# A change to a kernel

A Trainium2 kernel in raw Bass. Each change is traced through the code before it is run; then its result is given, and at the end why.

## The inputs

From the reference program:

~~~python
D_MODEL = 1024
BATCH = 1
SEQ = 512
DEPTH = 2
CTX_LEN = 256
GRID_W = 64
D_MIX = D_MODEL
ML_HEADS = 4
ML_DV = D_MIX // (2 * ML_HEADS)
ML_DK = ML_DV // 2
ML_CHUNK = 64
CONV_W = 5
NA_HEADS = 8
NA_DH = (D_MIX - ML_HEADS * ML_DV) // NA_HEADS
NA_WIN_H = 8
NA_WIN_W = 16
NA_QB = 16
NA_BAND_W = 2 * NA_WIN_W
ROPE_BASE = 10000.0
PEER_HEADS = 8
PEER_NKEYS = 128
PEER_EXPERTS = PEER_NKEYS * PEER_NKEYS
PEER_TOPK = 16
PEER_DKEY = 256
PEER_TB = 128
N_MOD = 6
ML_QK_W = 2 * ML_HEADS * ML_DK
ML_V_W = ML_HEADS * ML_DV
ML_G_W = 4 * ML_HEADS
NA_W = NA_HEADS * NA_DH
D_IN = ML_QK_W + 2 * ML_V_W + ML_G_W + 3 * NA_W
DEEPNORM_ALPHA = (2.0 * DEPTH) ** 0.25
DEEPNORM_BETA = (8.0 * DEPTH) ** -0.25
LN_EPS = 1e-5
kernel_name = 'hybrid_mlstm_natten_peer_dit'
_drawn_inputs = setup_inputs
def setup_inputs(seed: int = 0) -> dict:
    key = jax.random.key(seed)
    ks = jax.random.split(key, 20)
    f32 = jnp.float32
    def nrm(k, shape, scale):
        return scale * jax.random.normal(k, shape, f32)
    L = DEPTH
    gate_base = jnp.repeat(jnp.array([0.0, 3.0, 0.0, 3.0], f32), ML_HEADS)
    return {
        'x': nrm(ks[0], (BATCH, SEQ, D_MODEL), 1.0),
        'c': nrm(ks[1], (BATCH, D_MODEL), 1.0),
        'ctx': nrm(ks[2], (BATCH, CTX_LEN, D_MODEL), 1.0),
        'c_ctx': nrm(ks[3], (D_MODEL,), 1.0),
        'ada_w': nrm(ks[4], (L, D_MODEL, N_MOD * D_MODEL), D_MODEL ** -0.5),
        'ada_b': nrm(ks[5], (L, N_MOD * D_MODEL), 0.02),
        'w_in': nrm(ks[6], (L, D_MODEL, D_IN), D_MODEL ** -0.5),
        'b_gate': gate_base + nrm(ks[7], (L, ML_G_W), 0.1),
        'conv_w': nrm(ks[8], (L, CONV_W, ML_QK_W), CONV_W ** -0.5),
        'ml_norm_w': 1.0 + nrm(ks[9], (L, ML_V_W), 0.1),
        'na_rpb': nrm(ks[10], (L, NA_HEADS, 2 * NA_WIN_H - 1, 2 * NA_WIN_W - 1), 0.1),
        'w_out': nrm(ks[11], (L, D_MIX, D_MODEL), DEEPNORM_BETA * D_MIX ** -0.5),
        'ln1_w': 1.0 + nrm(ks[12], (L, D_MODEL), 0.1),
        'ln1_b': nrm(ks[13], (L, D_MODEL), 0.02),
        'peer_wq': nrm(ks[14], (L, D_MODEL, PEER_HEADS * PEER_DKEY), D_MODEL ** -0.5),
        'peer_keys': nrm(ks[15], (L, PEER_HEADS, 2, PEER_NKEYS, PEER_DKEY // 2), (PEER_DKEY // 2) ** -0.5),
        'peer_up': nrm(ks[16], (L, PEER_EXPERTS, D_MODEL), D_MODEL ** -0.5),
        'peer_down': nrm(ks[17], (L, PEER_EXPERTS, D_MODEL), DEEPNORM_BETA),
        'ln2_w': 1.0 + nrm(ks[18], (L, D_MODEL), 0.1),
        'ln2_b': nrm(ks[19], (L, D_MODEL), 0.02),
    }
def setup_inputs(seed=0):
    import zlib
    import numpy as np
    out = dict(_drawn_inputs(seed))
    spreads = {}
    factors = {'na_rpb': 4.967}
    for name, (base, spread) in spreads.items():
        noise = np.random.default_rng([zlib.crc32(name.encode()), seed]).standard_normal(out[name].shape)
        drawn = base * np.exp(spread * noise) if base else spread * noise
        out[name] = jnp.asarray(drawn.astype(out[name].dtype))
    for name, factor in factors.items():
        out[name] = (out[name] * factor).astype(out[name].dtype)
    return out
~~~

## The kernel

This version passes the check below. Parts that the changes do not touch are left out, as marked.

~~~python
from contextlib import ExitStack
import numpy as np
import concourse.bass as bass
# ... lines 4 to 9 stand in the diff
P = 128
D = 1024
KD = D // P
L = 2
CTX, SEQ = 256, 512
NT, NCT = (CTX + SEQ) // P, CTX // P
T = CTX + SEQ
GRID_W = 64
ROWS = SEQ // GRID_W
MLH, DV, DK = 4, 128, 64
NAH, DH = 8, 64
QB, BAND, WIN = 16, 32, 16
NBAND = GRID_W // QB
BAND_LO = [min(max(b * QB - WIN // 2, 0), GRID_W - BAND) for b in range(NBAND)]
LOC = ROWS * BAND
N_MOD = 6
SH1, SC1, G1, SH2, SC2, G2 = range(N_MOD)
D_IN = 3088
COL_ML, COL_V, COL_O, COL_G, COL_NQ, COL_NK, COL_NV = 0, 512, 1024, 1536, 1552, 2064, 2576
PH, NKEY, TOPK = 8, 128, 16
NEXP = NKEY * NKEY
ALPHA = (2.0 * L) ** 0.25
EPS = 1e-5
# ... lines 33 to 39 stand in the diff
    c[:, C_ID:C_ID + P] = np.eye(P)
    for m in range(P):
# ... lines 42 to 48 left out
    for b in range(NBAND):
# ... lines 50 to 53 left out
        c[:, C_MASK + b * LOC:C_MASK + (b + 1) * LOC] = np.tile(np.where(ok, 0.0, MASKED), (1, ROWS))
# ... lines 55 to 61 left out
    def __init__(self, eng, sem, token=None):
        self.eng, self.sem, self.token, self.n = eng, sem, token, 0
    def link(self, ins):
        self.n += 1
        ins.then_inc(self.sem, 1)
        self.eng.wait_ge(self.sem, self.n)
        return ins
    def restart(self):
        self.eng.sem_inc(self.token, 1)
        self.eng.sem_clear(self.sem)
        self.n = 0
def proj_jobs(l):
    q_ctx = l < L - 1
# ... lines 75 to 110 left out
def b_sources(j):
    return list(range(j, NCT)) if j < NCT else [0, 1] + list(range(j, NT))
def b_len(i, t0):
# ... lines 114 to 124 stand in the diff
    return max(n for n, j in enumerate(jobs) if j[0] == kind) + 1
# ... lines 126 to 128 left out
def ordinals(jobs):
    count, out = {"v": 0, "a": 0}, []
    for j in jobs:
# ... lines 132 to 148 stand in the diff
        iota = CN[:, C_IOTA:C_IOTA + TOPK]
        class Region:
            def __init__(self, at=0):
                self.at = at
            def __call__(self, *shape):
                n = int(np.prod(shape))
                v = arena[:, self.at:self.at + n]
                self.at += n
                assert self.at <= ARENA_W, self.at
                if len(shape) == 2:
                    return v.rearrange("p (a b) -> p a b", a=shape[0])
                if len(shape) == 3:
                    return v.rearrange("p (a b c) -> p a b c", a=shape[0], b=shape[1])
                return v
# ... lines 163 to 182 left out
        wtok_at = r.at
        wtok = r(2, KD, 512)
# ... lines 185 to 190 stand in the diff
        assert r.at <= sigo_at + NT * 512
        r = Region(vml_at)
        cvs = r(2, 776)
        rt = r(2, 512)
# ... lines 195 to 201 left out
        H = r(NT, 512)
# ... lines 203 to 210 left out
        WD = r(2, N_BLK)
        biasb = r(2, 4, LOC)
        prob = r(2, 512)
        probT = r(2, 512)
# ... lines 215 to 220 stand in the diff
        ln1r = r(2, D)
        tmp = r(2, D)
        lns = r(2, 2, 6)
# ... lines 224 to 254 stand in the diff
        gsum = r(PH)
        dots = r(TOPK)
        acts = r(TOPK)
# ... lines 258 to 263 stand in the diff
            if name not in sems:
                sems[name] = ctx.enter_context(nc.semaphore(name))
            return sems[name]
        barrier = sem("stage_barrier")
        bar_n = {}
        def meet(e, who):
            bar_n[who] = bar_n.get(who, 0) + 1
            e.drain()
            e.sem_inc(barrier, 1)
            e.wait_ge(barrier, 5 * bar_n[who])
            e.sem_inc(sem("stage_passed"), 1)
        def reset(e, who, scope, ch=None):
            if who == "dve":
                for name, x in sems.items():
                    if name.startswith(scope):
                        ins = e.sem_clear(x)
                ch.link(ins)
            meet(e, who)
# ... lines 282 to 285 left out
        def _(e):
            e.dma_start(sT[:], cT).then_inc(sem("c_loaded"), 16)
            e.dma_start(adab[0:2, :], ada_b.rearrange("(o l) n -> o (l n)", o=1).to_broadcast([2, L * N_MOD * D])).then_inc(sem("adab_loaded"), 16)
            for n in range(24):
                if n >= 3:
# ... lines 291 to 297 stand in the diff
                e.dma_start(mod_d[l], mod_v[0:2, l, :]).then_inc(sem("mod_stored"), 16)
            e.wait_ge(sem("mod_stored"), 16 * L)
            e.wait_ge(sem("x_loaded"), 16)
            e.wait_ge(sem("const_loaded"), 16)
            meet(e, "sp")
            for l in range(L):
                jobs = proj_jobs(l)
# ... lines 305 to 310 stand in the diff
                    col = (COL_V, COL_O, COL_NV)[n]
# ... lines 312 to 322 left out
                e.wait_ge(sem("L.proj_mm"), last_job(jobs, "X"))
# ... lines 324 to 327 left out
                e.dma_start(nwrow, ml_norm_w[l:l + 1, :].to_broadcast([P, 512])).then_inc(sem("L.nw_loaded"), 16)
                for h in range(MLH):
                    if h >= 2:
# ... lines 331 to 336 stand in the diff
                    e.dma_start(biasb[:, n % 2], bias[l, n // 2][:, 4 * (n % 2):4 * (n % 2) + 4, :]).then_inc(sem(f"L.bias_loaded{n % 2}"), 16)
                meet(e, "sp")
                e.dma_start(wo[:], w_out[l].rearrange("(k p) n -> p k n", p=P)).then_inc(sem("L.wo_loaded"), 16)
                for cnd in range(2):
# ... lines 341 to 358 stand in the diff
        @block.tensor
        def _(e):
            e.wait_ge(sem("silu_c"), 1)
            for n in range(24):
                e.wait_ge(sem(f"adaw_loaded{n % 3}"), 16 * (n // 3 + 1))
                if n >= 4:
                    e.wait_ge(sem("mod_row"), n - 3)
                for k in range(KD):
                    mm = e.matmul(ps[n % 4][0:2, :], sT[:, k, :], adaw[:, n % 3, k, :], start=(k == 0), stop=(k == KD - 1))
                mm.then_inc(sem("mod_mm"), 1)
            e.wait_ge(sem("mod_row"), 24)
            e.wait_ge(sem("const_loaded"), 16)
            for l in range(L):
                for c in range(N_MOD * KD):
                    mm = e.transpose(ps[4 + l][:, 2 * c:2 * c + 2], mod_v[0:2, l, c * P:(c + 1) * P], ident[0:2, 0:2])
                mm.then_inc(sem("modcol_t"), 1)
            e.wait_ge(sem("x_loaded"), 16)
            meet(e, "pe")
            for l in range(L):
# ... lines 378 to 505 left out
                for t in range(t0, NT):
# ... lines 507 to 509 left out
                    for hf in range(2):
                        for k in range(KD):
                            mm = e.matmul(ps[2 * (m % 4) + hf][:], mixT[:, k, t * P:(t + 1) * P], wo[:, k, hf * 512:(hf + 1) * 512],
# ... lines 513 to 577 stand in the diff
            ch = Chain(e, sem("act_chain"))
# ... lines 579 to 581 left out
            for l in range(L):
                q_ctx = l < L - 1
                t0 = 0 if q_ctx else NCT
                jobs = proj_jobs(l)
                n_conv = [0]
                def silu(c):
# ... lines 588 to 590 left out
                    if q_ctx or c >= 2:
                        e.activation(mlqk[:, c, 0:CTX], cvs[:, c % 2, 0:CTX], ACT.Silu).then_inc(sem("L.silu_ctx"), 1)
                    e.activation(ysil[:, c % 2, :], cvs[:, c % 2, 260:772], ACT.Silu).then_inc(sem("L.silu_done"), 1)
# ... lines 594 to 658 left out
                for n in range(len(att) + 1):
# ... lines 660 to 667 left out
                    if n >= 1:
# ... lines 669 to 673 left out
                        e.activation(probT[:, m % 2, a0:512], ps[2 + m % 2][:, a0:512], ACT.Copy).then_inc(sem("L.pT_ready"), 1)
                meet(e, "act")
                for t in range(t0, NT):
# ... lines 677 to 728 stand in the diff
            e.memset(epsc[:], EPS).then_inc(sem("eps_set"), 1)
            meet(e, "pool")
            for l in range(L):
                q_ctx = l < L - 1
# ... lines 733 to 737 left out
                for n in range(2 * NBAND):
# ... lines 739 to 741 left out
                    lat = uT[:, :, CTX:T].rearrange("p k (r w) -> p k r w", w=GRID_W)
# ... lines 743 to 770 stand in the diff
            ch = Chain(e, sem("dve_chain"))
            lc = Chain(e, sem("dve_loop_chain"), sem("dve_restarts"))
            e.wait_ge(sem("adab_loaded"), 16)
            for n in range(24):
                e.wait_ge(sem("mod_mm"), n + 1)
                one = 1.0 if (n % 12) // 2 in (SC1, SC2) else 0.0
                e.scalar_tensor_tensor(out=modrow[0:2, n * 512:(n + 1) * 512], in0=ps[n % 4][0:2, :], scalar=one,
                                       in1=adab[0:2, n * 512:(n + 1) * 512], op0=ALU.add, op1=ALU.add).then_inc(sem("mod_row"), 1)
# ... lines 779 to 782 left out
            for l in range(L):
                q_ctx = l < L - 1
# ... lines 785 to 823 left out
                for n, (kind, i, part, ev) in enumerate(jobs):
# ... lines 825 to 832 left out
                    bank = ps[n % 8]
                    width = SEQ if part == "x" else CTX
# ... lines 835 to 838 left out
                    if kind == "T":
                        ins = e.tensor_scalar(uT[:, i, tc], bank[:, 0:width], modcol[:, l, SC1 * KD + i, 1:2], modcol[:, l, SH1 * KD + i, 1:2], ALU.mult, ALU.add)
                    elif kind == "X":
# ... lines 842 to 849 stand in the diff
                        continue
# ... lines 851 to 967 left out
                for t in range(t0, NT):
# ... lines 969 to 979 left out
                    e.bn_aggr(mv, lns[:, 0].rearrange("p a b -> p (a b)")).then_inc(sem("L.var1"), 1)
# ... lines 981 to 983 left out
                    ch.link(e.tensor_scalar(w, w, mv[:, 0:1], sd[:, 1:2], ALU.subtract, ALU.mult))
# ... lines 985 to 998 stand in the diff
                        yield
                        for hf in range(2):
                            e.max_index(ti[:, hf, 0:8], tv[:, hf, 0:8], S[hf])
# ... lines 1002 to 1010 stand in the diff
                        lc.link(e.max(tv[:, 1, 8:16], sc[:, 1, :]))
# ... lines 1012 to 1038 left out
                            lc.link(e.tensor_reduce(e1[:, hf, :], o3, AX.X, ALU.add))
                            yield
# ... lines 1041 to 1068 stand in the diff
                                stage_index(un + 1, k // RING)
                            for _ in range(2):
                                next(steps, None)
# ... lines 1072 to 1120 stand in the diff
    from concourse import mybir as _mybir
    from concourse.bass_utils import run_bass_kernel_spmd as _run
    nc = _bacc.Bacc("TRN2", target_bir_lowering=False, num_devices=1)
    arrays = {}
    def inp(name, a):
        a = _np.ascontiguousarray(a)
        arrays[f"in_{name}"] = a
        return nc.dram_tensor(f"in_{name}", a.shape, _mybir.dt.from_np(a.dtype), kind="ExternalInput").ap()
# ... lines 1129 to 1134 left out
    row = k[None] // BAND - q[:, None] // QB + ROWS - 1
# ... lines 1136 to 1140 left out
    args = [
# ... lines 1142 to 1148 left out
        inp("ml_norm_w", i["ml_norm_w"]),
# ... lines 1150 to 1156 stand in the diff
        nc.dram_tensor("mod_rows", (L, 2, N_MOD * D), _mybir.dt.float32).ap(),
# ... lines 1158 to 1163 left out
~~~

## The check

Each version is built for the chip and then run in the instruction-level simulator with its race detector on. The run must end, and the outputs must be finite and agree with the reference within bounds. A version can fail by a data race, a semaphore race, a deadlock, NaN or inf, wrong values, a read of memory that it has not written, or a refusal by the build. The simulator fills memory that was never written with NaN and refuses most reads of bytes that still belong to an earlier tile.

## Change 1, to the kernel above

~~~diff
--- before.py
+++ after.py
@@ -4,6 +4,7 @@
 from concourse import mybir
 F32 = mybir.dt.float32
 U32 = mybir.dt.uint32
+BF16 = mybir.dt.bfloat16
 ALU = mybir.AluOpType
 ACT = mybir.ActivationFunctionType
 AX = mybir.AxisListType
@@ -33,7 +34,7 @@
 LOWEST = -3.0e38
 MASKED = -1.0e30
 RING = 8
-C_ID, C_ROT, C_TRI, C_IOTA, C_MASK, C_COS, C_SIN, C_END = 0, 128, 256, 512, 528, 1552, 2064, 2576
+C_ID, C_ROT, C_TRI, C_IOTA, C_KEEP, C_MASK, C_COS, C_SIN, C_END = 0, 128, 256, 512, 528, 528, 1552, 2064, 2576
 def shape_constants():
     c = np.zeros((P, C_END), np.float32)
     p = np.arange(P)
@@ -114,11 +115,8 @@
     if i < NCT:
         return SEQ + ((i + 1) * P if t0 == 0 else 0)
     return (i - 1) * P
-def segments(l):
-    return [(0, 0, NCT), (1, NCT, NT)] if l < L - 1 else [(1, NCT, NT)]
-def units_before(l, sg):
-    every = [(a, b) for a in range(L) for b in range(len(segments(a)))]
-    return PH * sum(segments(a)[b][2] - segments(a)[b][1] for a, b in every[:every.index((l, sg))])
+def tile_spans(l):
+    return [(0, 1), (1, 2), (2, NT - 1), (NT - 1, NT)] if l < L - 1 else [(0, NT - NCT - 1), (NT - NCT - 1, NT - NCT)]
 def attention_jobs(l):
     return [(b, h) for b in range(NBAND + (NCT if l < L - 1 else 0)) for h in range(NAH)]
 def last_job(jobs, kind):
@@ -132,17 +130,17 @@
         count[j[3]] += 1
         out.append(count[j[3]])
     return out
-def build(nc, xin, cT, consts, ada_w, ada_b, w_in, wg, bg, convw, ml_norm_w, bias, w_out, ln1, wq, keysT,
+def build(nc, xin, cT, consts, ada_w, ada_b, w_in, wg, bg, convw, ml_norm_w, bias, w_out, ln1, wqT, keysT,
           updown, ln2, mod_d, negm_d, out):
     with ExitStack() as ctx:
         def sb(name, shape, dt=F32):
             return ctx.enter_context(nc.sbuf_tensor(name, shape, dt))
         X = sb("X", [P, NT, D])
-        CN = sb("CN", [P, C_END])
+        CN = sb("CN", [P, C_KEEP])
         modcol = sb("modcol", [P, L, N_MOD * KD, 2])
         sT = sb("sT", [P, KD, 2])
         epsc = sb("epsc", [P, 1])
-        ARENA_W = 43800
+        ARENA_W = 45900
         arena = sb("arena", [P, ARENA_W])
         ident = CN[:, C_ID:C_ID + P]
         rot = CN[:, C_ROT:C_ROT + P]
@@ -185,6 +183,8 @@
         wgs = r(KD, 16)
         convs = r(4, 5)
         bgs = r(2)
+        cosr = r(SEQ)
+        sinr = r(SEQ)
         r = Region(sigo_at)
         raw = r(2, 776)
         ysil = r(2, 512)
@@ -215,6 +215,7 @@
         nmax = r(2)
         rsum = r(2)
         rinv = r(2)
+        masks = r(NBAND, LOC)
         r = Region()
         wo = r(KD, D)
         g1r = r(2, D)
@@ -224,31 +225,30 @@
         mv = r(2)
         sd = r(2)
         r = Region()
-        qT = r(2 * PH, T)
-        peer_top = r.at
-        puT = r(KD, T)
-        wqs = r(3, KD, P)
-        r = Region(peer_top)
+        wk = r(KD, 2 * PH * NKEY)
+        wk_flat = wk.rearrange("p k n -> p (k n)")
+        wq_at = r.at
         ring = r(RING, 2 * D)
-        keys = r(2 * PH, NKEY)
+        keys_at = r.at
         u = r(D)
+        u_next = r(D)
+        uTs = r(KD, P)
         sc2r, sh2r, g2r = r(D), r(D), r(D)
         ln2r = r(2, D)
         junk = r(D)
-        prod = r(2, D)
+        prod = junk.bitcast(BF16).rearrange("p (a d) -> p a d", a=2)
         diag = r(2, P)
-        qs = r(2, P)
         zero = r(P)
         idx16 = r(TOPK).bitcast(U32)
         sc = r(2, NKEY)
+        cand2 = sc.rearrange("p a b -> p (a b)")
         tv = r(2, TOPK)
         ti = r(2, TOPK).bitcast(U32)
         cand = r(256)
-        cand2 = r(256)
+        oh = cand
         tt = r(TOPK)
         pos = r(TOPK).bitcast(U32)
         hilo = r(2, TOPK).bitcast(U32)
-        oh = r(256)
         e1 = r(2, TOPK)
         eidx_all = r((NT + 1) * PH * TOPK).bitcast(U32)
         gate_all = r((NT + 1) * PH * TOPK)
@@ -258,6 +258,8 @@
         lns2 = r(2, 6)
         mv2 = r(2)
         sd2 = r(2)
+        wqs = Region(wq_at)(2 * PH, D)
+        keys = Region(keys_at)(2 * PH, NKEY)
         ps = [ctx.enter_context(nc.psum_tensor(f"ps{i}", [P, 512], F32)) for i in range(8)]
         sems = {}
         def sem(name):
@@ -291,7 +293,7 @@
                     e.wait_ge(sem("mod_mm"), n - 2)
                 e.dma_start(adaw[:, n % 3], ada_w[n // 12].rearrange("(k p) n -> p k n", p=P)[:, :, (n % 12) * 512:(n % 12 + 1) * 512]).then_inc(sem(f"adaw_loaded{n % 3}"), 16)
                 if n == 2:
-                    e.dma_start(CN[:], consts).then_inc(sem("const_loaded"), 16)
+                    e.dma_start(CN[:], consts[:, 0:C_KEEP]).then_inc(sem("const_loaded"), 16)
                     e.dma_start(X[:], xin.rearrange("(t p) d -> p t d", p=P)).then_inc(sem("x_loaded"), 16)
             e.wait_ge(sem("mod_row"), 24)
             for l in range(L):
@@ -305,6 +307,8 @@
                 e.dma_start(wgs[:], wg[l]).then_inc(sem("L.small_loaded"), 16)
                 e.dma_start(bgs[0:8, :], bg[l]).then_inc(sem("L.small_loaded"), 16)
                 e.dma_start(convs[:], convw[l]).then_inc(sem("L.small_loaded"), 16)
+                e.dma_start(cosr, consts[:, C_COS:C_COS + SEQ]).then_inc(sem("L.rotary_loaded"), 16)
+                e.dma_start(sinr, consts[:, C_SIN:C_SIN + SEQ]).then_inc(sem("L.rotary_loaded"), 16)
                 wv = w_in[l].rearrange("(k p) n -> p k n", p=P)
                 chunks = [COL_ML + c * P for c in range(4)] + [COL_NQ + c * P for c in range(4)] + [COL_NK + c * P for c in range(4)]
                 def load_tok(n):
@@ -331,6 +335,7 @@
                         e.wait_ge(sem("L.arg_ready"), (h - 1) * NT)
                     for d in range(2):
                         e.dma_start(negm[:, h % 2, d, :], negm_d[l, d, h:h + 1, :].to_broadcast([P, T])).then_inc(sem(f"L.negm_loaded{h % 2}"), 16)
+                e.dma_start(masks.rearrange("p a b -> p (a b)"), consts[:, C_MASK:C_MASK + NBAND * LOC]).then_inc(sem("L.masks_loaded"), 16)
                 for n in range(2 * NBAND):
                     if n >= 2:
                         e.wait_ge(sem("L.bias_used"), 4 * (n - 1))
@@ -341,18 +346,24 @@
                     e.dma_start(g1r[:, cnd], mod_d[l, cnd:cnd + 1, G1 * D:(G1 + 1) * D].to_broadcast([P, D])).then_inc(sem("L.row1_loaded"), 16)
                 e.dma_start(ln1r[:].rearrange("p a b -> p (a b)"), ln1[l:l + 1, :].to_broadcast([P, 2 * D])).then_inc(sem("L.row1_loaded"), 16)
                 meet(e, "sp")
-                for n in range(2 * PH):
-                    if n >= 3:
-                        e.wait_ge(sem("L.q_mm"), (n - 2) * (2 if l < L - 1 else 1))
-                    e.dma_start(wqs[:, n % 3], wq[l].rearrange("(k p) n -> p k n", p=P)[:, :, n * P:(n + 1) * P]).then_inc(sem(f"L.wq_loaded{n % 3}"), 16)
+                e.dma_start(keys[:], keysT[l]).then_inc(sem("L.keys_loaded"), 16)
+                for c in range(2 * PH):
+                    e.dma_start(wqs[:, c, :], wqT[l, c * P:(c + 1) * P, :]).then_inc(sem(f"L.wq_loaded{c % 4}"), 16)
+                cnd = 0 if l < L - 1 else 1
+                def mod_row(dst, cnd, v, name):
+                    e.dma_start(dst, mod_d[l, cnd:cnd + 1, v * D:(v + 1) * D].to_broadcast([P, D])).then_inc(sem(name), 16)
+                mod_row(sc2r, cnd, SC2, "L.row2_loaded")
+                mod_row(sh2r, cnd, SH2, "L.row2_loaded")
+                mod_row(g2r, cnd, G2, "L.row2_loaded")
+                e.dma_start(ln2r[:].rearrange("p a b -> p (a b)"), ln2[l:l + 1, :].to_broadcast([P, 2 * D])).then_inc(sem("L.row2_loaded"), 16)
                 meet(e, "sp")
-                for sg, (cnd, t0, t1) in enumerate(segments(l)):
-                    e.dma_start(keys[:], keysT[l]).then_inc(sem("S.row2_loaded"), 16)
-                    for row, v in ((sc2r, SC2), (sh2r, SH2), (g2r, G2)):
-                        e.dma_start(row, mod_d[l, cnd:cnd + 1, v * D:(v + 1) * D].to_broadcast([P, D])).then_inc(sem("S.row2_loaded"), 16)
-                    e.dma_start(ln2r[:].rearrange("p a b -> p (a b)"), ln2[l:l + 1, :].to_broadcast([P, 2 * D])).then_inc(sem("S.row2_loaded"), 16)
-                    meet(e, "sp")
-                    reset(e, "sp", "S.")
+                if l < L - 1:
+                    e.wait_ge(sem("L.u_ready"), NCT)
+                    mod_row(sc2r, 1, SC2, "L.u_rows_changed")
+                    mod_row(sh2r, 1, SH2, "L.u_rows_changed")
+                    e.wait_ge(sem("L.acc_free"), NCT + 1)
+                    mod_row(g2r, 1, G2, "L.g_row_changed")
+                meet(e, "sp")
                 reset(e, "sp", "L.")
             e.dma_start(out[0].rearrange("(t p) d -> p t d", p=P), X[:, NCT:NT, :]).then_inc(sem("out_stored"), 16)
             e.wait_ge(sem("out_stored"), 16)
@@ -513,65 +524,66 @@
                                           start=(k == 0), stop=(k == KD - 1))
                     mm.then_inc(sem("L.y_ready"), 1)
                 meet(e, "pe")
-                n = 0
-                for k in range(KD):
-                    for part in range(0 if q_ctx else 1, 2):
-                        if n >= 8:
-                            e.wait_ge(sem("L.pu_evac"), n - 7)
-                        for a, t in enumerate(range(NCT) if part == 0 else range(NCT, NT)):
-                            mm = e.transpose(ps[n % 8][:, a * P:(a + 1) * P], X[:, t, k * P:(k + 1) * P], ident)
-                        mm.then_inc(sem("L.pu_mm"), 1)
-                        n += 1
-                e.wait_ge(sem("L.pu_evac"), n)
-                m = 0
-                for c in range(2 * PH):
-                    e.wait_ge(sem(f"L.wq_loaded{c % 3}"), 16 * (c // 3 + 1))
-                    for part in range(0 if q_ctx else 1, 2):
-                        if m >= 8:
-                            e.wait_ge(sem("L.q_evac"), m - 7)
-                        cols, width = (slice(0, CTX), CTX) if part == 0 else (slice(CTX, T), SEQ)
-                        for k in range(KD):
-                            mm = e.matmul(ps[m % 8][:, 0:width], wqs[:, c % 3, k, :], puT[:, k, cols], start=(k == 0), stop=(k == KD - 1))
-                        mm.then_inc(sem("L.q_mm"), 1)
-                        m += 1
+                e.wait_ge(sem("L.keys_loaded"), 16)
+                for n in range(4 * PH):
+                    c, j = n // 2, n % 2
+                    if j == 0:
+                        e.wait_ge(sem(f"L.wq_loaded{c % 4}"), 16 * (c // 4 + 1))
+                    if n >= 8:
+                        e.wait_ge(sem(f"L.wk_evac_{'av'[j]}"), (n - 8) // 2 + 1)
+                    for k in range(4):
+                        mm = e.matmul(ps[n % 8][:, k * P:(k + 1) * P], wqs[:, c, (4 * j + k) * P:(4 * j + k + 1) * P], keys[:, c, :], start=True, stop=True)
+                    mm.then_inc(sem("L.wk_mm"), 1)
                 meet(e, "pe")
-                for sg, (cnd, ta, tb) in enumerate(segments(l)):
-                    nt = tb - ta
-                    keys_flat = keys[:].rearrange("p a b -> p (a b)")
-                    def key_scores(unit, h):
-                        e.wait_ge(sem("S.qs_ready"), unit + 1)
-                        e.sem_inc(sem("S.pe_token"), 1)
-                        e.wait_ge(sem("S.route_read"), unit + 1)
-                        for hf in range(2):
-                            mm = e.matmul(ps[2][:, hf * NKEY:(hf + 1) * NKEY], qs[:, hf, :], keys_flat[:, bass.ds((2 * h + hf) * NKEY, NKEY)], start=True, stop=True)
-                        mm.then_inc(sem("S.key_mm"), 1)
-                    def weigh(n, k):
-                        e.wait_ge(sem("S.diag_ready"), n + (k + 1))
-                        for hf in range(2):
-                            mm = e.matmul(ps[hf][:], diag[:, k % 2, :], ring[:, k % RING, D + hf * 512:D + (hf + 1) * 512],
-                                          start=False, stop=False, skip_group_check=True)
-                        mm.then_inc(sem("S.slot_done"), 1)
-                    def tile(t, route):
-                        e.wait_ge(sem("S.acc_free"), t + 1)
-                        for hf in range(2):
-                            e.matmul(ps[hf][:], zero, CN[:, C_COS:C_COS + 512], start=True, stop=False, skip_group_check=True)
-                        with e.Fori(0, PH) as h:
-                            if route:
-                                key_scores(t * PH + h + PH, h)
-                            for k in range(TOPK):
-                                weigh(t * (PH * TOPK) + h * TOPK, k)
-                        for hf in range(2):
-                            mm = e.matmul(ps[hf][:], zero, CN[:, C_COS:C_COS + 512], start=False, stop=True, skip_group_check=True)
-                        mm.then_inc(sem("S.acc_ready"), 1)
-                    e.wait_ge(sem("S.row2_loaded"), 80)
-                    e.wait_ge(sem("S.zero_set"), 2)
+                nt = NT - t0
+                def turn_u(t):
+                    e.wait_ge(sem("L.u_ready"), t + 1)
+                    for k in range(KD):
+                        mm = e.transpose(ps[4 + k // 4][:, (k % 4) * P:(k % 4 + 1) * P], u_next[:, k * P:(k + 1) * P], ident)
+                    mm.then_inc(sem("L.uT_mm"), 1)
+                def key_scores(unit, h, lead):
+                    if lead < 2 or unit >= 1:
+                        e.wait_ge(sem("L.route_read"), unit + 2 - lead)
+                    bank = ps[2 + (unit % 2 if lead == 2 else 0)]
+                    for k in range(KD):
+                        mm = e.matmul(bank[:, 0:2 * NKEY], uTs[:, k, :], wk_flat[:, bass.ds(h * (2 * NKEY) + k * (2 * PH * NKEY), 2 * NKEY)],
+                                      start=(k == 0), stop=(k == KD - 1))
+                    mm.then_inc(sem("L.key_mm"), 1)
+                def weigh(n, k):
+                    e.wait_ge(sem("L.diag_ready"), n + (k + 1))
+                    for hf in range(2):
+                        mm = e.matmul(ps[hf][:], diag[:, k % 2, :], ring[:, k % RING, D + hf * 512:D + (hf + 1) * 512],
+                                      start=False, stop=False, skip_group_check=True)
+                    mm.then_inc(sem("L.slot_done"), 1)
+                def tile(t, more):
+                    e.wait_ge(sem("L.acc_free"), t + 1)
+                    for hf in range(2):
+                        e.matmul(ps[hf][:], zero, ln2r[:, 0, 0:512], start=True, stop=False, skip_group_check=True)
+                    if more:
+                        turn_u(t + 1)
+                        e.wait_ge(sem("L.uT_ready"), t + 2)
+                        e.sem_inc(sem("pe_token"), 1)
                     with e.Fori(0, PH) as h:
-                        key_scores(h, h)
-                    with e.Fori(0, nt - 1) as t:
-                        tile(t, True)
-                    tile(nt - 1, False)
-                    meet(e, "pe")
-                    reset(e, "pe", "S.")
+                        if more:
+                            key_scores(t * PH + h + PH, h, 1)
+                        for k in range(TOPK):
+                            weigh(t * (PH * TOPK) + h * TOPK, k)
+                    for hf in range(2):
+                        mm = e.matmul(ps[hf][:], zero, ln2r[:, 0, 0:512], start=False, stop=True, skip_group_check=True)
+                    mm.then_inc(sem("L.acc_ready"), 1)
+                e.wait_ge(sem("L.row2_loaded"), 64)
+                e.wait_ge(sem("L.zero_set"), 2)
+                turn_u(0)
+                e.wait_ge(sem("L.uT_ready"), 1)
+                for h in range(PH):
+                    key_scores(h, h, 2)
+                for ta, tb in tile_spans(l):
+                    if tb - ta > 1:
+                        with e.Fori(ta, tb) as t:
+                            tile(t, True)
+                    else:
+                        tile(ta, tb < nt)
+                meet(e, "pe")
                 reset(e, "pe", "L.")
         @block.scalar
         def _(e):
@@ -677,52 +689,47 @@
                     e.wait_ge(sem("L.var1"), t - t0 + 1)
                     e.activation(sd[:, 0:1], mv[:, 1:2], ACT.Sqrt, bias=epsc[:, 0:1]).then_inc(sem("L.sd1"), 1)
                 meet(e, "act")
-                n = 0
-                for k in range(KD):
-                    for part in range(0 if q_ctx else 1, 2):
-                        tc, width = (slice(0, CTX), CTX) if part == 0 else (slice(CTX, T), SEQ)
-                        e.wait_ge(sem("L.pu_mm"), n + 1)
-                        e.activation(puT[:, k, tc], ps[n % 8][:, 0:width], ACT.Identity, scale=modcol[:, l, SC2 * KD + k, part:part + 1],
-                                     bias=modcol[:, l, SH2 * KD + k, part:part + 1]).then_inc(sem("L.pu_evac"), 1)
-                        n += 1
-                m = 0
-                for c in range(2 * PH):
-                    for part in range(0 if q_ctx else 1, 2):
-                        tc, width = (slice(0, CTX), CTX) if part == 0 else (slice(CTX, T), SEQ)
-                        e.wait_ge(sem("L.q_mm"), m + 1)
-                        e.activation(qT[:, c, tc], ps[m % 8][:, 0:width], ACT.Copy).then_inc(sem("L.q_evac"), 1)
-                        m += 1
+                for n in range(0, 4 * PH, 2):
+                    c = n // 2
+                    e.wait_ge(sem("L.wk_mm"), n + 1)
+                    e.activation(wk[:, 0:4, c * NKEY:(c + 1) * NKEY], ps[n % 8][:, :].rearrange("p (k n) -> p k n", k=4), ACT.Copy).then_inc(sem("L.wk_evac_a"), 1)
                 meet(e, "act")
-                for sg, (cnd, ta, tb) in enumerate(segments(l)):
-                    nt = tb - ta
-                    def stage_queries(unit, h, t):
-                        e.wait_ge(sem("S.key_mm"), unit + 1)
-                        e.sem_inc(sem("S.act_token"), 1)
-                        e.activation(qs[:], qT[:, bass.ds(2 * h, 2), bass.ds(t * P, P)], ACT.Copy).then_inc(sem("S.qs_ready"), 1)
-                    def gate_exp(t):
-                        e.wait_ge(sem("S.route_done"), t * PH + PH)
-                        e.sem_inc(sem("S.act_token"), 1)
-                        e.activation(gate_all[:, bass.ds(t * PH * TOPK, PH * TOPK)], gate_all[:, bass.ds(t * PH * TOPK, PH * TOPK)], ACT.Exp).then_inc(sem("S.gexp"), 1)
-                    def tile(t, route):
-                        with e.Fori(0, PH) as h:
-                            if route:
-                                stage_queries(t * PH + h + PH, h, t + (ta + 1))
-                            for k in range(TOPK):
-                                e.wait_ge(sem("S.dot_done"), t * (PH * TOPK) + h * TOPK + (k + 1))
-                                e.activation(acts[:, k:k + 1], dots[:, k:k + 1], ACT.Gelu_apprx_tanh).then_inc(sem("S.act_done"), 1)
-                        if route:
-                            gate_exp(t + 1)
-                        e.wait_ge(sem("S.var2"), t + 1)
-                        e.activation(sd2[:, 0:1], mv2[:, 1:2], ACT.Sqrt, bias=epsc[:, 0:1]).then_inc(sem("S.sd2"), 1)
-                    e.sem_inc(sem("S.key_mm"), 1)
+                nt = NT - t0
+                def keep_uT(t):
+                    e.wait_ge(sem("L.uT_mm"), t + 1)
+                    e.sem_inc(sem("act_token"), 1)
+                    e.wait_ge(sem("L.key_mm"), t * PH)
+                    e.sem_inc(sem("act_token"), 1)
+                    for j in range(2):
+                        ins = e.activation(uTs[:, 4 * j:4 * j + 4, :], ps[4 + j][:, :].rearrange("p (k n) -> p k n", k=4), ACT.Copy)
+                    ins.then_inc(sem("L.uT_ready"), 1)
+                def gate_exp(t):
+                    e.wait_ge(sem("L.route_done"), t * PH + PH)
+                    e.sem_inc(sem("act_token"), 1)
+                    e.activation(gate_all[:, bass.ds(t * PH * TOPK, PH * TOPK)], gate_all[:, bass.ds(t * PH * TOPK, PH * TOPK)], ACT.Exp).then_inc(sem("L.gexp"), 1)
+                def tile(t, more):
+                    if more:
+                        keep_uT(t + 1)
                     with e.Fori(0, PH) as h:
-                        stage_queries(h, h, ta)
-                    gate_exp(0)
-                    with e.Fori(0, nt - 1) as t:
-                        tile(t, True)
-                    tile(nt - 1, False)
-                    meet(e, "act")
-                    reset(e, "act", "S.")
+                        for k in range(TOPK):
+                            e.wait_ge(sem("L.dot_done"), t * (PH * TOPK) + h * TOPK + (k + 1))
+                            e.activation(acts[:, k:k + 1], dots[:, k:k + 1], ACT.Gelu_apprx_tanh).then_inc(sem("L.act_done"), 1)
+                    if more:
+                        gate_exp(t + 1)
+                    e.wait_ge(sem("L.var2"), t + 1)
+                    e.activation(sd2[:, 0:1], mv2[:, 1:2], ACT.Sqrt, bias=epsc[:, 0:1]).then_inc(sem("L.sd2"), 1)
+                e.wait_ge(sem("L.uT_mm"), 1)
+                for j in range(2):
+                    ins = e.activation(uTs[:, 4 * j:4 * j + 4, :], ps[4 + j][:, :].rearrange("p (k n) -> p k n", k=4), ACT.Copy)
+                ins.then_inc(sem("L.uT_ready"), 1)
+                gate_exp(0)
+                for ta, tb in tile_spans(l):
+                    if tb - ta > 1:
+                        with e.Fori(ta, tb) as t:
+                            tile(t, True)
+                    else:
+                        tile(ta, tb < nt)
+                meet(e, "act")
                 reset(e, "act", "L.")
         @block.gpsimd
         def _(e):
@@ -743,28 +750,27 @@
                     e.tensor_copy(ubT[:, n % 2].rearrange("p k (r w) -> p k r w", r=4),
                                   lat[:, :, 4 * a:4 * a + 4, BAND_LO[b]:BAND_LO[b] + BAND]).then_inc(sem("L.band_ready"), 1)
                 meet(e, "pool")
+                e.wait_ge(sem("L.masks_loaded"), 16)
                 for n in range(2 * NBAND):
                     e.wait_ge(sem(f"L.bias_loaded{n % 2}"), 16 * (n // 2 + 1))
                     for q in range(4):
-                        ins = e.tensor_tensor(biasb[:, n % 2, q, :], biasb[:, n % 2, q, :], CN[:, C_MASK + (n // 2) * LOC:C_MASK + (n // 2 + 1) * LOC], ALU.add)
+                        ins = e.tensor_tensor(biasb[:, n % 2, q, :], biasb[:, n % 2, q, :], masks[:, n // 2, :], ALU.add)
                     ins.then_inc(sem("L.bias_ready"), 1)
                 meet(e, "pool")
                 meet(e, "pool")
                 meet(e, "pool")
-                for sg, (cnd, ta, tb) in enumerate(segments(l)):
-                    nt = tb - ta
-                    e.sem_inc(sem("S.slot_done"), RING)
-                    with e.Fori(0, nt * PH) as un:
-                        for k in range(TOPK):
-                            if k % RING == 0:
-                                e.wait_ge(sem("S.idx_ready"), un * 2 + (k // RING + 1))
-                                e.sem_inc(sem("S.pool_token"), 1)
-                            e.wait_ge(sem("S.slot_done"), un * TOPK + (k + 1))
-                            e.sem_inc(sem("S.pool_token"), 1)
-                            e.indirect_dma_start(ring[:, k % RING, :], None, updown,
-                                                 bass.IndirectOffsetOnAxis(ap=idx16[:, k:k + 1], axis=0)).then_inc(sem(f"rows{k % RING}"), 16)
-                    meet(e, "pool")
-                    reset(e, "pool", "S.")
+                nt = NT - (0 if q_ctx else NCT)
+                e.sem_inc(sem("L.slot_done"), RING)
+                with e.Fori(0, nt * PH) as un:
+                    for k in range(TOPK):
+                        if k % RING == 0:
+                            e.wait_ge(sem("L.idx_ready"), un * 2 + (k // RING + 1))
+                            e.sem_inc(sem("pool_token"), 1)
+                        e.wait_ge(sem("L.slot_done"), un * TOPK + (k + 1))
+                        e.sem_inc(sem("pool_token"), 1)
+                        e.indirect_dma_start(ring[:, k % RING, :], None, updown,
+                                             bass.IndirectOffsetOnAxis(ap=idx16[:, k:k + 1], axis=0)).then_inc(sem(f"rows{k % RING}"), 16)
+                meet(e, "pool")
                 reset(e, "pool", "L.")
         @block.vector
         def _(e):
@@ -842,8 +848,10 @@
                         ins = e.tensor_copy(gcol, bank[:, 0:4 * NT * 8])
                     elif kind == "R":
                         e.wait_ge(sem("L.silu_done"), i + 1)
-                        e.tensor_tensor(rt[:, 0, :], ysil[:, i % 2, :], CN[:, C_COS:C_COS + SEQ], ALU.mult)
-                        ch.link(e.tensor_tensor(rt[:, 1, :], bank[:], CN[:, C_SIN:C_SIN + SEQ], ALU.mult))
+                        if i == 0:
+                            e.wait_ge(sem("L.rotary_loaded"), 32)
+                        e.tensor_tensor(rt[:, 0, :], ysil[:, i % 2, :], cosr, ALU.mult)
+                        ch.link(e.tensor_tensor(rt[:, 1, :], bank[:], sinr, ALU.mult))
                         ch.link(e.tensor_tensor(mlqk[:, i, CTX:T], rt[:, 0, :], rt[:, 1, :], ALU.add))
                         e.sem_inc(sem("L.rope_done"), 1)
                         e.sem_inc(sem("L.proj_evac_v"), 1)
@@ -985,14 +993,19 @@
                     ch.link(e.tensor_tensor(w, w, ln1r[:, 0, :], ALU.mult))
                     ch.link(e.tensor_tensor(X[:, t, :], w, ln1r[:, 1, :], ALU.add))
                 meet(e, "dve")
+                for n in range(1, 4 * PH, 2):
+                    c = n // 2
+                    e.wait_ge(sem("L.wk_mm"), n + 1)
+                    e.tensor_copy(wk[:, 4:8, c * NKEY:(c + 1) * NKEY], ps[n % 8][:, :].rearrange("p (k n) -> p k n", k=4)).then_inc(sem("L.wk_evac_v"), 1)
                 meet(e, "dve")
-                for sg, (cnd, ta, tb) in enumerate(segments(l)):
-                    nt = tb - ta
+                if True:
+                    nt = NT - t0
+                    u_before = 0 if l == 0 else PH * NT
                     UN = TOPK
-                    def route(un):
-                        e.wait_ge(sem("S.key_mm"), un + 2)
-                        e.sem_inc(sem("S.dve_token"), 1)
-                        S = [ps[2][:, hf * NKEY:(hf + 1) * NKEY] for hf in range(2)]
+                    def route(un, bank=2):
+                        e.wait_ge(sem("L.key_mm"), un + 1)
+                        e.sem_inc(sem("L.dve_token"), 1)
+                        S = [ps[bank][:, hf * NKEY:(hf + 1) * NKEY] for hf in range(2)]
                         e.max(tv[:, 0, 0:8], S[0])
                         yield
                         lc.link(e.max(tv[:, 1, 0:8], S[1]))
@@ -1002,9 +1015,9 @@
                             yield
                         e.match_replace(sc[:, 0, :], tv[:, 0, 0:8], S[0], LOWEST)
                         yield
-                        e.match_replace(sc[:, 1, :], tv[:, 1, 0:8], S[1], LOWEST).then_inc(sem("S.route_read"), 1)
-                        e.wait_ge(sem("S.route_read"), un + 2)
-                        e.sem_inc(sem("S.dve_token"), 1)
+                        e.match_replace(sc[:, 1, :], tv[:, 1, 0:8], S[1], LOWEST).then_inc(sem("L.route_read"), 1)
+                        e.wait_ge(sem("L.route_read"), un + 2)
+                        e.sem_inc(sem("L.dve_token"), 1)
                         yield
                         e.max(tv[:, 0, 8:16], sc[:, 0, :])
                         yield
@@ -1041,28 +1054,28 @@
                         lc.link(e.tensor_scalar(e1[:, 0, :], e1[:, 0, :], float(NKEY), float(l * NEXP), ALU.mult, ALU.add))
                         yield
                         e.tensor_tensor(eidx_all[:, bass.ds(un * UN, UN)], e1[:, 0, :], e1[:, 1, :], ALU.add)
-                        e.tensor_scalar(gate_all[:, bass.ds(un * UN, UN)], tt, tt[:, 0:1], None, ALU.subtract).then_inc(sem("S.route_done"), 1)
-                        e.wait_ge(sem("S.route_done"), un + 1)
+                        e.tensor_scalar(gate_all[:, bass.ds(un * UN, UN)], tt, tt[:, 0:1], None, ALU.subtract).then_inc(sem("L.route_done"), 1)
+                        e.wait_ge(sem("L.route_done"), un + 1)
                         yield
                     def stage_index(un, half):
-                        e.tensor_copy(idx16[:, 8 * half:8 * half + 8], eidx_all[:, bass.ds(un * UN + 8 * half, 8)]).then_inc(sem("S.idx_ready"), 1)
+                        e.tensor_copy(idx16[:, 8 * half:8 * half + 8], eidx_all[:, bass.ds(un * UN + 8 * half, 8)]).then_inc(sem("L.idx_ready"), 1)
                     def gate_norm(t):
-                        e.wait_ge(sem("S.gexp"), t + 1)
+                        e.wait_ge(sem("L.gexp"), t + 1)
                         g = gate_all[:, bass.ds(t * PH * TOPK, PH * TOPK)].rearrange("p (h k) -> p h k", h=PH)
                         lc.restart()
                         lc.link(e.tensor_reduce(gsum, g, AX.X, ALU.add))
                         lc.link(e.reciprocal(gsum, gsum))
                         lc.link(e.tensor_tensor(g, g, gsum.unsqueeze(2).to_broadcast([P, PH, TOPK]), ALU.mult))
                     def make_diag(un, k):
-                        e.wait_ge(sem("S.act_done"), un * UN + (k + 1))
-                        e.wait_ge(sem("S.slot_done"), un * UN + (k - 1 + RING))
-                        e.tensor_scalar(diag[:, k % 2, :], ident, acts[:, k:k + 1], gate_all[:, bass.ds(un * UN + k, 1)], ALU.mult, ALU.mult).then_inc(sem("S.diag_ready"), 1)
+                        e.wait_ge(sem("L.act_done"), un * UN + (k + 1))
+                        e.wait_ge(sem("L.slot_done"), un * UN + (k - 1 + RING))
+                        e.tensor_scalar(diag[:, k % 2, :], ident, acts[:, k:k + 1], gate_all[:, bass.ds(un * UN + k, 1)], ALU.mult, ALU.mult).then_inc(sem("L.diag_ready"), 1)
                     def unit(t, h, steps):
                         un = t * PH + h
                         lc.restart()
                         for k in range(TOPK):
-                            e.wait_ge(sem(f"rows{k % RING}"), un * 32 + (32 * units_before(l, sg) + 16 * (k // RING + 1)))
-                            e.tensor_tensor_reduce(prod[:, k % 2, :], ring[:, k % RING, 0:D], u, 1.0, 0.0, ALU.mult, ALU.add, dots[:, k:k + 1]).then_inc(sem("S.dot_done"), 1)
+                            e.wait_ge(sem(f"rows{k % RING}"), un * 32 + (32 * u_before + 16 * (k // RING + 1)))
+                            e.tensor_tensor_reduce(prod[:, k % 2, :], ring[:, k % RING, 0:D], u, 1.0, 0.0, ALU.mult, ALU.add, dots[:, k:k + 1]).then_inc(sem("L.dot_done"), 1)
                             if k >= 1:
                                 make_diag(un, k - 1)
                             if k % RING == RING - 1:
@@ -1072,49 +1085,66 @@
                         for _ in steps:
                             pass
                         make_diag(un, TOPK - 1)
-                    def tile(t, more):
-                        xt = X[:, bass.ds(t + ta, 1), :]
+                    def modulate(t):
+                        e.wait_ge(sem("L.uT_mm"), t)
+                        e.sem_inc(sem("dve_token"), 1)
+                        lc.link(e.tensor_tensor(u_next, X[:, bass.ds(t + t0, 1), :].rearrange("p a d -> p (a d)"), sc2r, ALU.mult))
+                        e.tensor_tensor(u_next, u_next, sh2r, ALU.add).then_inc(sem("L.u_ready"), 1)
+                    def tile(t, more, static_first, late):
+                        xt = X[:, bass.ds(t + t0, 1), :]
                         lc.restart()
-                        lc.link(e.tensor_tensor(u, xt.rearrange("p a d -> p (a d)"), sc2r, ALU.mult))
-                        lc.link(e.tensor_tensor(u, u, sh2r, ALU.add))
+                        lc.link(e.tensor_copy(u, u_next))
+                        if more:
+                            if l < L - 1 and not static_first:
+                                e.wait_ge(sem("L.u_rows_changed"), 32)
+                            modulate(t + 1)
                         with e.Fori(0, PH) as h:
                             unit(t, h, route(t * PH + h + PH) if more else iter(()))
                         if more:
                             gate_norm(t + 1)
-                        e.wait_ge(sem("S.acc_ready"), t + 1)
+                        if l < L - 1 and late:
+                            e.wait_ge(sem("L.g_row_changed"), 16)
+                        e.wait_ge(sem("L.acc_ready"), t + 1)
                         lc.restart()
                         for hf in range(2):
                             c = slice(hf * 512, (hf + 1) * 512)
                             ins = e.tensor_tensor(junk[:, c], ps[hf][:], g2r[:, c], ALU.mult)
-                        ins.then_inc(sem("S.acc_free"), 1)
-                        e.wait_ge(sem("S.acc_free"), t + 2)
+                        ins.then_inc(sem("L.acc_free"), 1)
+                        e.wait_ge(sem("L.acc_free"), t + 2)
                         lc.link(e.scalar_tensor_tensor(out=junk, in0=xt.rearrange("p a d -> p (a d)"), scalar=ALPHA, in1=junk, op0=ALU.mult, op1=ALU.add))
                         e.bn_stats(lns2[:, 0, :], junk[:, 0:512])
                         lc.link(e.bn_stats(lns2[:, 1, :], junk[:, 512:D]))
-                        e.bn_aggr(mv2, lns2.rearrange("p a b -> p (a b)")).then_inc(sem("S.var2"), 1)
-                        e.wait_ge(sem("S.sd2"), t + 1)
+                        e.bn_aggr(mv2, lns2.rearrange("p a b -> p (a b)")).then_inc(sem("L.var2"), 1)
+                        e.wait_ge(sem("L.sd2"), t + 1)
                         lc.link(e.reciprocal(sd2[:, 1:2], sd2[:, 0:1]))
                         lc.link(e.tensor_scalar(junk, junk, mv2[:, 0:1], sd2[:, 1:2], ALU.subtract, ALU.mult))
                         lc.link(e.tensor_tensor(junk, junk, ln2r[:, 0, :], ALU.mult))
                         lc.link(e.tensor_tensor(xt.rearrange("p a d -> p (a d)"), junk, ln2r[:, 1, :], ALU.add))
-                    e.memset(zero, 0.0).then_inc(sem("S.zero_set"), 1)
-                    e.memset(eidx_all[:, nt * PH * UN:nt * PH * UN + UN], 0).then_inc(sem("S.zero_set"), 1)
-                    e.sem_inc(sem("S.route_read"), 1)
-                    e.sem_inc(sem("S.acc_free"), 1)
-                    with e.Fori(0, PH) as h:
+                    e.memset(zero, 0.0).then_inc(sem("L.zero_set"), 1)
+                    e.memset(eidx_all[:, nt * PH * UN:nt * PH * UN + UN], 0).then_inc(sem("L.zero_set"), 1)
+                    e.sem_inc(sem("L.route_read"), 1)
+                    e.sem_inc(sem("L.acc_free"), 1)
+                    e.wait_ge(sem("L.row2_loaded"), 64)
+                    lc.restart()
+                    lc.link(e.tensor_tensor(u_next, X[:, t0, :], sc2r, ALU.mult))
+                    e.tensor_tensor(u_next, u_next, sh2r, ALU.add).then_inc(sem("L.u_ready"), 1)
+                    e.wait_ge(sem("L.u_ready"), 1)
+                    for h in range(PH):
                         lc.restart()
-                        for _ in route(h):
+                        for _ in route(h, 2 + h % 2):
                             pass
+                        if h == 0:
+                            stage_index(0, 0)
+                            stage_index(0, 1)
                     gate_norm(0)
-                    stage_index(0, 0)
-                    stage_index(0, 1)
-                    e.wait_ge(sem("S.row2_loaded"), 80)
-                    with e.Fori(0, nt - 1) as t:
-                        tile(t, True)
-                    tile(nt - 1, False)
+                    for ta, tb in tile_spans(l):
+                        if tb - ta > 1:
+                            with e.Fori(ta, tb) as t:
+                                tile(t, True, False, ta >= NCT)
+                        else:
+                            tile(ta, tb < nt, ta == 0, ta >= NCT)
                     meet(e, "dve")
-                    reset(e, "dve", "S.", ch)
-                reset(e, "dve", "L.", ch)
+                    reset(e, "dve", "L.", ch)
 def kernel(**inputs):
     import numpy as _np
     import concourse.bacc as _bacc
@@ -1150,7 +1180,7 @@
         inp("bias", _np.stack(spread, 1)),
         inp("w_out", i["w_out"]),
         inp("ln1", _np.concatenate([i["ln1_w"], i["ln1_b"]], -1)),
-        inp("wq", i["peer_wq"]),
+        inp("wq", i["peer_wq"].transpose(0, 2, 1)),
         inp("keys", i["peer_keys"].reshape(L, 2 * PH, NKEY, P).transpose(0, 3, 1, 2)),
         inp("updown", _np.concatenate([i["peer_up"].reshape(L * NEXP, D), i["peer_down"].reshape(L * NEXP, D)], -1)),
         inp("ln2", _np.concatenate([i["ln2_w"], i["ln2_b"]], -1)),
~~~

### Trace

**Step 1, the hunks in order.**
- Constants: `BF16` is added. `C_KEEP` = 528, so CN keeps only the first 528 columns.
- `tile_spans` replaces `segments` and `units_before`.
- `build`: `wqT` replaces `wq`. CN becomes [128, 528] and the arena 45900 words.
- Regions: `cosr`, `sinr` and `masks` are new. In the last stage come `wk`, `u_next` and `uTs`, with `prod` over `junk`, `cand2` over `sc`, `oh` over `cand`, `wqs` over `ring`, and `keys` over `u` and `u_next`.
- SP: loads of cos, sin, masks, keys, sixteen `wqs` slices and modulation rows; row changes at the latent boundary.
- PE: 32 groups of key-weight products, then `turn_u`, `key_scores`, `tile`.
- ACT and DVE split the evacuation of `wk`. ACT copies `uTs`; DVE builds `u_next`.
- Pool: masks come from the new buffer, and one gather loop covers all tiles.
- Most `S.` semaphores become `L.` ones; `pe_token`, `act_token` and `pool_token` lose the prefix. The host passes `peer_wq` transposed.

**Step 2, space.** Arena 45900·4 = 183600 bytes, X 24576, CN 2112, modcol 768, sT 64, epsc 4: together 211124. The usable partition is about 208 KiB, 212992 bytes, and the sum was 210916 before. The last-stage region: `wk` ends at 16384, `ring` at 32768, `u`, `u_next`, `uTs` at 35840, the rows at 38912, `ln2r` 40960, `junk` 41984, `diag` 42240, `zero` 42368; the remaining small ones end at 44904, below 45900. Other `sb` calls, if any, are left out.

**Step 3, overlays.** `wqs` occupies 16384 to 32768, and `keys` 32768 to 34816, exactly `u` and `u_next`. Do gathers or `u_next` writes begin while PE still reads? Pool's gather loop and DVE's first `u_next` write come after the meet that follows the `wk` work, and `meet` drains PE. Closed. The early rows go to 35840 and above, clear of both. `prod` shares `junk`: the tile-end write of `junk` waits `L.acc_ready`, which lies behind every `dot_done`, and the next tile's `prod` follows a linked read. `cand2` and `oh` depend on left-out lines of `route`; the printed links give no conflict.

**Step 4, meets per layer.** After the LN1 stage each engine has one meet for LN1, one for `wk`, one for the tiles and one in `reset`. Pool's three consecutive meets cover the attention, LN1 and `wk` ends. The counts agree.

**Step 5, the `wqs` loads.** SP issues:
`for c in range(2 * PH):` `e.dma_start(wqs[:, c, :], ...).then_inc(sem(f"L.wq_loaded{c % 4}"), 16)`.
There is no wait in this loop. `L.wq_loaded0` therefore takes c = 0, 4, 8, 12, all in flight together. PE waits `16 * (c // 4 + 1)`: for c = 0 it wants 16, for c = 4 it wants 32, for c = 12 it wants 64.

Can the wait of 16 be met by other increments than those of c = 0? In the Trainium skill, the page "DMA: Bandwidth & Descriptors" says that a copy's engines finish independently, each adding one, and that two DMAs in flight on one semaphore can let the earlier wait pass before its data has landed. It also says that completion is not FIFO per issuing engine. So twelve increments from c = 0 and four from c = 4 make 16, with part of slice 0 still missing.

Does anything else separate c from c + 4? The old loop had `if n >= 3: e.wait_ge(sem("L.q_mm"), ...)`, which held load n until load n − 3 had been consumed. That wait went away with the block. The new buffer has sixteen slots, so reuse is no longer a reason to wait, but the semaphore is still shared. The other waits PE makes here, `keys_loaded` ≥ 16 and `wk_evac_*`, order nothing among SP's loads. Only c = 12 to 15 wait for the whole total. Finding: twelve of the sixteen slice waits can be met by the wrong increments.

**Step 6, other shared DMA semaphores.** `rotary_loaded` 32 of two, `row2_loaded` 64 of four, `u_rows_changed` 32 of two: all wait for totals. `rows{k}` is paced by `slot_done`; `u_before` for layer 1 is 8·6 = 48 units, matching 32 increments per unit. None repeats step 5.

**Step 7, the `wk` banks.** n = 8 reuses bank 0 and waits `wk_evac_a` ≥ 1; n = 9 waits `wk_evac_v` ≥ 1; n = 31 waits v ≥ 12, the evacuation of n = 23. Each bank has one writer and one reader. Output rows are the model dimension, columns the keys, so `wk[:, k, c*128:...]` gives the score weights wanted. Each group ends in its own start and stop, so bit clearing in the bank destroys no partial sum.

**Step 8, scores and the turning of `u`.** Units 0 to 7 alternate banks 2 and 3; unit 1 waits `route_read` ≥ 1, the seed; unit 2 waits 2, route 0 done. Unit 8 in bank 2 waits 9, after routes 0 to 7. `modulate(1)` waits `uT_mm` ≥ 1. `keep_uT(1)` waits `key_mm` ≥ 8, so `uTs` is no longer read. Last layer-0 turn: tile 4 makes tile 5, with `key_mm` ≥ 40. Tile 5 runs with `more` false. The counts hold.

**Step 9, row changes.** `u_ready` ≥ 2 comes once tiles 0 and 1 are modulated; `modulate(2)` in tile 1 waits 32. `acc_free` ≥ 3 follows tile 1's read of `g2r`; tile 2 waits `g_row_changed`. Ordered.

**Step 10, indices.** `stage_index(0, …)` follows route 0's own `route_done` wait. Later halves are staged after `rows` for k = 7 and 15, so gathers have read the old indices. The zero matmuls read `ln2r` after `row2_loaded` ≥ 64, finite values.

**Step 11, weighing.** The lifetimes, banks and handshakes traced close; the load loop does not. Step 5 is met in layer 0 and holds by the structure of the code on every run, since nothing orders the increments of c and c + 4. The unordered read of `wqs` is the same fault's consequence. The forecast is a semaphore race on `L.wq_loaded0`; doubt remains only over whether the detector treats one queue's copies as ordered.

Verdict before the run: it fails with a semaphore race (chance of passing: 27 in 100).

### Result

The version failed with a semaphore race.

~~~text
SemaphoreRace: PE (I-2293) waits for semaphore $133 L.wq_loaded0 >= 16, which can be met by SP (I-189) (incremented it to 16) and also by SP (I-201) (incremented it to 64): on hardware the wait may pass after either.
~~~

## Trying a fix

Step 5 found this fault: SP's load for c = 0 (I-189) raises L.wq_loaded0 to 16 and the one for c = 12 (I-201) to 64, while PE (I-2293) waits for 16. The repair can make every wait on the four semaphores count all four of its loads; this needs no further semaphores.

~~~diff
--- before.py
+++ after.py
@@ -529,5 +529,5 @@
                     c, j = n // 2, n % 2
                     if j == 0:
-                        e.wait_ge(sem(f"L.wq_loaded{c % 4}"), 16 * (c // 4 + 1))
+                        e.wait_ge(sem(f"L.wq_loaded{c % 4}"), 64)
                     if n >= 8:
                         e.wait_ge(sem(f"L.wk_evac_{'av'[j]}"), (n - 8) // 2 + 1)
~~~

Each of the four semaphores receives four increments of 16 per layer, so 64 can be met only when all four of its slices have landed. SP waits for nothing from PE while it issues them, so no deadlock follows, and the reset clears the counts between layers. Buffers and semaphore numbers stay as they are. The remaining doubt is a second fault in the long tile stage that this early stop kept out of sight. Chance of passing: 83 in 100.

The patched version passed the check.

The pass confirms that a wait of 64, the total of four loads, ends the race and shows no second fault; the patched version was not run on a chip. The patch cures the fault but orders more than needed: PE starts on slice 0 only after slices 4, 8 and 12 have landed, and by c = 3 it has awaited all sixteen. That gives up most of the overlap of products and loads, which a semaphore per slice in SP's loop and PE's wait would keep.

## Why change 1 failed

A wait below the total of what is in flight on a DMA semaphore does not say which copy has landed. The Trainium skill's DMA page gives the ground: a copy's 16 engines finish independently. Before the change, the `L.q_mm` wait held each load from the fourth on until PE had used the slice three loads earlier. By the skill page a chip is harmed too: PE could multiply by a `wqs` slice that has only partly landed (not run).

The trace in hindsight. The forecast was right, and step 5 decided it: it took the shared semaphore, the absent wait and the partial thresholds together. It illustrated the mix-up with c = 0 and c = 4, while the message pairs c = 0 with c = 12; both pairs share the semaphore. The result settles the doubt in step 11: for this wait of 16 on the semaphore they share, the checker does not treat these copies of one queue as completing in order. Step 3 rested on left-out lines of `route` for `cand2` and `oh`; the patched version's pass reports nothing against those overlays in the simulator.

To carry over. When a change gives every DMA load its own slot and so drops the wait that paced the loads, check whether several of them still count on one semaphore that a consumer awaits at a partial total.
